# Re-timed final-norm tail in down_end: the third quarter of the columns starts earlier and its row scaling moves to the Vector engine

A Trainium2 kernel in Tile, reviewed for correctness before it was run.

## The reference

~~~python
import math
import jax, jax.numpy as jnp
from jax import lax
import numpy as np
D_MODEL = 1024
BATCH = 1
SEQ = 1024
DEPTH = 2
CHUNK = 64
LEFT_CHUNKS = 8
BAND = LEFT_CHUNKS + 1
ATTN_HEAD_DIM = 64
ATTN_HEADS = D_MODEL // ATTN_HEAD_DIM
MAX_REL = 256
DN_HEAD_DIM = 128
DN_HEADS = D_MODEL // DN_HEAD_DIM
DN_WIDTH = DN_HEADS * DN_HEAD_DIM
CONV_K = 4
D_FF = 4 * D_MODEL
EPS = 1e-6
N_MIXERS = 2
N_ATTN_LAYERS = (DEPTH + 1) // 2
N_DN_LAYERS = DEPTH // 2
kernel_name = "hybrid_chunk_attn_gated_deltanet_encoder"
def rmsnorm(x, w):
    xf = x.astype(jnp.float32)
    y = xf * lax.rsqrt(jnp.mean(xf * xf, axis=-1, keepdims=True) + EPS)
    return (y * w.astype(jnp.float32)).astype(x.dtype)
def l2norm(x):
    xf = x.astype(jnp.float32)
    return xf * lax.rsqrt(jnp.sum(xf * xf, axis=-1, keepdims=True) + EPS)
def chunked_rel_attention(h, w_qkv, rel_bias, w_o):
    B, S, _ = h.shape
    nc = S // CHUNK
    qkv = h @ w_qkv
    q, k, v = jnp.split(qkv, 3, axis=-1)
    q = q.reshape(B, S, ATTN_HEADS, ATTN_HEAD_DIM)
    k = k.reshape(B, S, ATTN_HEADS, ATTN_HEAD_DIM)
    v = v.reshape(B, S, ATTN_HEADS, ATTN_HEAD_DIM)
    pad = ((0, 0), (LEFT_CHUNKS * CHUNK, 0), (0, 0), (0, 0))
    kpad = jnp.pad(k, pad)
    vpad = jnp.pad(v, pad)
    q_off = jnp.arange(CHUNK)[:, None]
    k_off = jnp.arange(BAND * CHUNK)[None, :] - LEFT_CHUNKS * CHUNK
    dist = jnp.clip(q_off - k_off, -MAX_REL, MAX_REL) + MAX_REL
    bias = rel_bias[:, dist].astype(jnp.float32)
    scale = ATTN_HEAD_DIM ** -0.5
    def one_chunk(c):
        start = c * CHUNK
        q_c = lax.dynamic_slice_in_dim(q, start, CHUNK, axis=1)
        k_b = lax.dynamic_slice_in_dim(kpad, start, BAND * CHUNK, axis=1)
        v_b = lax.dynamic_slice_in_dim(vpad, start, BAND * CHUNK, axis=1)
        s = jnp.einsum('bqhd,bkhd->bhqk', q_c, k_b,
                       preferred_element_type=jnp.float32) * scale + bias[None]
        k_abs = start - LEFT_CHUNKS * CHUNK + jnp.arange(BAND * CHUNK)
        s = jnp.where((k_abs >= 0)[None, None, None, :], s, -jnp.inf)
        p = jax.nn.softmax(s, axis=-1).astype(v.dtype)
        return jnp.einsum('bhqk,bkhd->bqhd', p, v_b)
    o = lax.map(one_chunk, jnp.arange(nc))
    o = jnp.moveaxis(o, 0, 1).reshape(B, S, D_MODEL)
    return o @ w_o
def causal_conv(x, w):
    S = x.shape[1]
    xp = jnp.pad(x, ((0, 0), (CONV_K - 1, 0), (0, 0)))
    y = xp[:, 0:S] * w[0]
    for j in range(1, CONV_K):
        y = y + xp[:, j:j + S] * w[j]
    return y
def chunk_gated_delta_rule(q, k, v, g, beta):
    B, S, H, dk = q.shape
    dv = v.shape[-1]
    nc = S // CHUNK
    def to_chunks(t):
        t = t.astype(jnp.float32).reshape((B, nc, CHUNK, H) + t.shape[3:])
        return jnp.moveaxis(t, 3, 1)
    q, k, v, g, beta = map(to_chunks, (q, k, v, g, beta))
    gc = jnp.cumsum(g, axis=-1)
    idx = jnp.arange(CHUNK)
    incl = idx[:, None] >= idx[None, :]
    strict = idx[:, None] > idx[None, :]
    decay = jnp.exp(jnp.where(incl, gc[..., :, None] - gc[..., None, :], -jnp.inf))
    kb = k * beta[..., None]
    vb = v * beta[..., None]
    L = jnp.where(strict, jnp.einsum('bhnid,bhnjd->bhnij', kb, k) * decay, 0.0)
    M = L + jnp.eye(CHUNK, dtype=jnp.float32)
    rhs = jnp.concatenate([vb, kb * jnp.exp(gc)[..., None]], axis=-1)
    sol = lax.linalg.triangular_solve(M, rhs, left_side=True, lower=True,
                                      unit_diagonal=True)
    u, w = sol[..., :dv], sol[..., dv:]
    qk = jnp.einsum('bhnid,bhnjd->bhnij', q, k) * decay
    q_dec = q * jnp.exp(gc)[..., None]
    k_dec = k * jnp.exp(gc[..., -1:] - gc)[..., None]
    g_last = jnp.exp(gc[..., -1])
    xs = tuple(jnp.moveaxis(t, 2, 0) for t in (u, w, qk, q_dec, k_dec, g_last))
    def step(state, inp):
        u_c, w_c, qk_c, qd_c, kd_c, gl_c = inp
        v_new = u_c - jnp.einsum('bhck,bhkv->bhcv', w_c, state)
        o_c = jnp.einsum('bhck,bhkv->bhcv', qd_c, state) + jnp.einsum('bhij,bhjv->bhiv', qk_c, v_new)
        state = state * gl_c[..., None, None] + jnp.einsum('bhck,bhcv->bhkv', kd_c, v_new)
        return state, o_c
    s0 = jnp.zeros((B, H, dk, dv), jnp.float32)
    _, o = lax.scan(step, s0, xs)
    o = jnp.transpose(o, (1, 0, 3, 2, 4))
    return o.reshape(B, S, H, dv)
def gated_deltanet(h, w_in, conv_w, a_log, dt_bias, head_norm, w_o):
    B, S, _ = h.shape
    proj = h @ w_in
    qkv = proj[..., :3 * DN_WIDTH]
    z = proj[..., 3 * DN_WIDTH:4 * DN_WIDTH]
    a = proj[..., 4 * DN_WIDTH:4 * DN_WIDTH + DN_HEADS]
    b = proj[..., 4 * DN_WIDTH + DN_HEADS:]
    qkv = jax.nn.silu(causal_conv(qkv, conv_w))
    q, k, v = jnp.split(qkv, 3, axis=-1)
    q = l2norm(q.reshape(B, S, DN_HEADS, DN_HEAD_DIM)) * (DN_HEAD_DIM ** -0.5)
    k = l2norm(k.reshape(B, S, DN_HEADS, DN_HEAD_DIM))
    v = v.reshape(B, S, DN_HEADS, DN_HEAD_DIM)
    beta = jax.nn.sigmoid(b.astype(jnp.float32))
    g = -jnp.exp(a_log.astype(jnp.float32)) * jax.nn.softplus(
        a.astype(jnp.float32) + dt_bias.astype(jnp.float32))
    o = chunk_gated_delta_rule(q, k, v, g, beta)
    o = rmsnorm(o, head_norm) * jax.nn.silu(
        z.astype(jnp.float32).reshape(B, S, DN_HEADS, DN_HEAD_DIM))
    return o.reshape(B, S, DN_WIDTH).astype(h.dtype) @ w_o
def squared_relu_mlp(h, w_up, w_down):
    return jnp.square(jax.nn.relu(h @ w_up)) @ w_down
def setup_inputs(seed: int = 0) -> dict:
    key = jax.random.key(seed)
    ks = jax.random.split(key, 18)
    f32 = jnp.float32
    def nrm(k, shape, fan_in, gain=1.0):
        return jax.random.normal(k, shape, f32) * (gain * fan_in ** -0.5)
    def gains(k, shape):
        return 1.0 + 0.02 * jax.random.normal(k, shape, f32)
    NA, NB = N_ATTN_LAYERS, N_DN_LAYERS
    x = jax.random.normal(ks[0], (BATCH, SEQ, D_MODEL), f32)
    attn_norm = gains(ks[1], (NA, D_MODEL))
    attn_w_qkv = nrm(ks[2], (NA, D_MODEL, 3 * D_MODEL), D_MODEL)
    attn_rel_bias = 0.1 * jax.random.normal(ks[3], (NA, ATTN_HEADS, 2 * MAX_REL + 1), f32)
    attn_w_o = nrm(ks[4], (NA, D_MODEL, D_MODEL), D_MODEL)
    dn_norm = gains(ks[5], (NB, D_MODEL))
    dn_w_in = nrm(ks[6], (NB, D_MODEL, 4 * DN_WIDTH + 2 * DN_HEADS), D_MODEL)
    dn_conv_w = nrm(ks[7], (NB, CONV_K, 3 * DN_WIDTH), CONV_K)
    dn_a_log = jnp.log(jax.random.uniform(ks[8], (NB, DN_HEADS), f32, 1.0, 16.0))
    dt = jnp.exp(jax.random.uniform(ks[9], (NB, DN_HEADS), f32,
                                    math.log(1e-3), math.log(1e-1)))
    dn_dt_bias = dt + jnp.log(-jnp.expm1(-dt))
    dn_head_norm = gains(ks[10], (NB, DN_HEAD_DIM))
    dn_w_o = nrm(ks[11], (NB, DN_WIDTH, D_MODEL), DN_WIDTH)
    mlp_norm = gains(ks[12], (DEPTH, D_MODEL))
    mlp_w_up = nrm(ks[13], (DEPTH, D_MODEL, D_FF), D_MODEL)
    mlp_w_down = nrm(ks[14], (DEPTH, D_FF, D_MODEL), D_FF, gain=0.5)
    final_norm = gains(ks[15], (D_MODEL,))
    return {"x": x, "attn_norm": attn_norm, "attn_w_qkv": attn_w_qkv,
            "attn_rel_bias": attn_rel_bias, "attn_w_o": attn_w_o,
            "dn_norm": dn_norm, "dn_w_in": dn_w_in, "dn_conv_w": dn_conv_w,
            "dn_a_log": dn_a_log, "dn_dt_bias": dn_dt_bias, "dn_head_norm": dn_head_norm,
            "dn_w_o": dn_w_o, "mlp_norm": mlp_norm, "mlp_w_up": mlp_w_up,
            "mlp_w_down": mlp_w_down, "final_norm": final_norm}
def reference(x, attn_norm, attn_w_qkv, attn_rel_bias, attn_w_o,
              dn_norm, dn_w_in, dn_conv_w, dn_a_log, dn_dt_bias, dn_head_norm, dn_w_o,
              mlp_norm, mlp_w_up, mlp_w_down, final_norm):
    for i in range(DEPTH):
        j = i // N_MIXERS
        if i % N_MIXERS == 0:
            x = x + chunked_rel_attention(rmsnorm(x, attn_norm[j]), attn_w_qkv[j],
                                          attn_rel_bias[j], attn_w_o[j])
        else:
            x = x + gated_deltanet(rmsnorm(x, dn_norm[j]), dn_w_in[j], dn_conv_w[j],
                                   dn_a_log[j], dn_dt_bias[j], dn_head_norm[j], dn_w_o[j])
        x = x + squared_relu_mlp(rmsnorm(x, mlp_norm[i]), mlp_w_up[i], mlp_w_down[i])
    return rmsnorm(x, final_norm)
_drawn_inputs = setup_inputs
def setup_inputs(seed=0):
    import zlib
    import numpy as np
    out = dict(_drawn_inputs(seed))
    spreads = {}
    factors = {'attn_norm': 8.0,
     'attn_rel_bias': 5.131,
     'dn_norm': 3.475,
     'dn_head_norm': 16.223,
     'mlp_norm': 3.303,
     'final_norm': 8.173}
    for name, (base, spread) in spreads.items():
        noise = np.random.default_rng([zlib.crc32(name.encode()), seed]).standard_normal(out[name].shape)
        drawn = base * np.exp(spread * noise) if base else spread * noise
        out[name] = __import__('jax').numpy.asarray(drawn.astype(out[name].dtype))
    for name, factor in factors.items():
        out[name] = (out[name] * factor).astype(out[name].dtype)
    return out
~~~

## The kernel before

This version passed the check below.

Parts that the change does not touch are left out, as marked.

~~~python
from contextlib import ExitStack
import concourse.bass as bass
import concourse.tile as tile
from concourse import mybir
from concourse.masks import make_identity
F32 = mybir.dt.float32
F32R = mybir.dt.float32r
I32 = mybir.dt.int32
AF = mybir.ActivationFunctionType
ALU = mybir.AluOpType
AX = mybir.AxisListType
PSUM = bass.MemoryType.PSUM
DRAM = bass.MemoryType.DRAM
P = 128
D = 1024
S = 1024
KT = D // P
HB = 512
BIG = 1.0e30
EPS = 1e-6
LAG = 2
FILL = 2
ET = mybir.EngineType
ENG = {ET.Activation, ET.DVE, ET.Pool, ET.PE}
SUMS = ("t1", "t2", "t3", "t4")
RAWS = ("11", "21", "22")
RAW = ((0, 0), (1, 0), (1, 1))
NAMES = ("11", "t2", "21", "t3", "t1", "t4", "22")
PRIORITY = {"dn_scans": 0, "dn_decays": 2, "dn_blocks": 3, "dn_solves": 0.5, "dn_inverses": 2,
            "dn_prep_values": 4, "dn_prep_queries": 5, "dn_loads": 2, "dn_outs": 7}
LATE = {5: 2, 6: 1, 7: 0}
ATT = (3, 2, 0.5, 1, 1, 0.7, 0.6)
RINGS = {"pt": 2, "po": 2, "sp": 1, "pr": 6, "bias": 3, "thi": 4, "tlo": 3, "oh": 1, "ot": 2}
ENGINES = {"dn_solves": ("vector",), "dn_decays": ("scalar",)}
POOLED = (4, 5, 6, 7)
# ... lines 36 to 55 left out
class Pools:
    def __init__(self, first, tags, second):
        self.first, self.tags, self.second = first, tags, second
    def tile(self, *args, tag, **more):
        return (self.first if tag in self.tags else self.second).tile(*args, tag=tag, **more)
ORD0 = (0, 1, 4, 6, 3, 5, 7, 2)
ORD1 = (1, 0, 3, 2, 5, 4, 7, 6)
BESIDE = {18: "as", 19: "as", 20: "ash", 21: "as00h", 22: "0" * 9 + "ash", 23: "0ash", 24: "0as000", 25: "as0h", 26: "as", 27: "xas0", 28: "as",
          29: "as", 30: "as", 31: "aso1"}
TAIL = "0111s2" + "1" * 8 + "2" * 10 + "20" + "1" * 8 + "2" * 8
G = {'u_first':64,'u_second':1,'u_other':0,'u_last':0, 'm_order': 8, 'load': 2.0, 'dload': 2.0, 'dload0': 2.0, 'att0': 3, 'att1': 2, 'att2': 0.5, 'att3': 1, 'att4': 1, 'att5': 0.7, 'att6': 0.6, 'abias': 5, 'aw': 6, 'arl': 4, 'dn_scans': 0, 'dn_decays': 2, 'dn_blocks': 3, 'dn_solves': 0.5, 'dn_inverses': 2, 'dn_prep_values': 4, 'dn_prep_queries': 5, 'dn_loads': 2, 'dn_outs': 7, 'dw': 8, 'drl': 6, 'dgates': 0.5, 'devac': 1, 'dkeys': 4, 'sl_gates': 5.1, 'sl_load': 3.2, 'sl_solve': 9.0, 'sl_inv': 5.0, 'sl_inv2': 3.0, 'sl_u12': 3.0, 'sl_keys': 2.6, 'sl_bias': 3.0, 'sl_kdup': 2.5, 'sl_front': 0.3, 'sl_split': 0.3, 'sl_out': 0.3, 'sl_od': 2.5, 'sl_arl': 1.0, 'sl_drl': 1.0, 'c_pe': 0.3, 'c_other': 0.15, 'c_small': 0.12}
class Clock:
# ... lines 68 to 75 left out
    def cost(self, engine, op, args, more):
# ... lines 77 to 92 left out
        if engine == "gpsimd":
            return 0.25 + n / 1200 if op == "tensor_scalar" else 0.15 + n / 470
        t = 0.1 + n / 1220 + 0.09 * any(hasattr(more.get(x), "shape") for x in ("scale", "bias"))
        for f, table in ((AF.Exp, 0), (AF.Silu, 1)):
            if args[2] == f and self.table != table:
# ... lines 98 to 100 left out
    def spend(self, engine, op, args, more):
        start = max(self.at[engine], self.now)
        if self.by not in (None, engine):
            start = max(start, self.end)
        elif self.by == "vector" and (self.cost(engine, op, args, more) < 0.3 or op == "tensor_reduce"):
            start += G["c_small"]
        self.at[engine] = start + self.cost(engine, op, args, more)
# ... lines 108 to 149 left out
class Trunk:
    def __init__(self, ctx, tc, a, phases=5):
        self.tc, self.nc, self.a = tc, tc.nc, a
        nc = self.nc
        self.const = ctx.enter_context(tc.tile_pool(name="const", bufs=1))
        self.wp = ctx.enter_context(tc.tile_pool(name="wp", bufs=2))
        self.hp = ctx.enter_context(tc.tile_pool(name="hp", bufs=1))
        self.sm = ctx.enter_context(tc.tile_pool(name="sm", bufs=2))
        self.dr = ctx.enter_context(tc.tile_pool(name="dr", bufs=1, space=DRAM))
        self.np = ctx.enter_context(tc.tile_pool(name="np", bufs=1))
        self.acc = ctx.enter_context(tc.tile_pool(name="acc", bufs=2, space=PSUM))
        self.n = 0
        self.wq = nc.sync
        self.const.tile([P, 32], F32, name="room0", tag="room0")
        self.ident = self.const.tile([P, P], F32, name="ident")
        make_identity(nc, self.ident)
        self.ones = self.const.tile([P, 1], F32, name="ones")
        nc.vector.memset(self.ones, 1.0)
        self.norms = self.const.tile([P, 5, KT], F32, name="norms")
        nc.scalar.dma_start(self.norms, a["norms"])
        self.const.tile([P, 16], F32, name="room1", tag="room1")
        self.sm.tile([P, 24], F32, name="room2", tag="room2", bufs=1)
# ... lines 172 to 174 left out
    def split(self, hi, lo, src):
        self.nc.scalar.activation(hi, src, AF.Copy)
        self.nc.vector.tensor_tensor(lo, src, hi.bitcast(F32), ALU.subtract)
    def load_w(self, src):
        raw = self.wp.tile([P, KT, P], F32, name=self.nm("wraw"), tag="wraw")
        self.wq.dma_start(raw, src)
        hi = self.wp.tile([P, KT, P], F32R, name=self.nm("whi"), tag="whi")
        lo = self.wp.tile([P, KT, P], F32R, name=self.nm("wlo"), tag="wlo")
        self.nc.scalar.activation(hi, raw, AF.Copy)
        self.nc.vector.tensor_tensor(lo, raw, hi.bitcast(F32), ALU.subtract)
        return hi, lo
# ... lines 186 to 197 left out
    def bank(self):
        return self.acc.tile([P, HB], F32, name=self.nm("acc"), tag="acc")
    def nt(self):
        return self.np.tile([P, HB], F32, name=self.nm("nt"), tag="nt", bufs=3)
# ... lines 202 to 212 left out
    def rsqrt_steps(self, v, n, who=""):
        nc = self.nc
        sm = self.d1 if who else self.sm
        t = sm.tile([P, n], I32, name=self.nm("rt"), tag="rt" + who, bufs=2)
        y = sm.tile([P, n], F32, name=self.nm("ry"), tag="ry" + who, bufs=4)
        u = sm.tile([P, n], F32, name=self.nm("ru"), tag="ru" + who, bufs=2)
# ... lines 219 to 234 left out
    def inv_rms(self, h, s, aux, square=False):
# ... lines 236 to 240 left out
        v = self.sm.tile([P, n], F32, name=self.nm("rv"), tag="rv")
        nc.vector.tensor_scalar(v, ps[:, :n], 1.0 / D, EPS, ALU.mult, ALU.add)
        r = self.rsqrt(v, n)
        if square:
            r2 = self.sm.tile([P, n], F32, name=self.nm("r2"), tag="r2")
# ... lines 246 to 248 left out
    def inv_rms2(self, sums):
# ... lines 250 to 254 left out
        v = self.sm.tile([P, 8], F32, name=self.nm("rv"), tag="rv")
# ... lines 256 to 258 left out
    def row_bcast(self, col, dst, aux):
# ... lines 260 to 265 left out
        if dst is not None:
            nc.scalar.activation(dst, ps[:, : n * P], AF.Copy)
        return ps[:, : n * P]
    def square_sum(self, x, k, h, s, tmp):
# ... lines 270 to 277 left out
    def scale_split(self, x, w, part):
        nc = self.nc
        hi, lo = part
        nc.scalar.activation(hi, x, AF.Copy, scale=w)
        nc.vector.scalar_tensor_tensor(lo, x, w, hi.bitcast(F32), ALU.mult, ALU.subtract)
    def ap_bank(self):
        return self.ap.tile([P, HB], F32, name=self.nm("aux"), tag="aux")
    def sqt(self):
        return self.ap.tile([P, HB], F32, name=self.nm("sqt"), tag="sqt")
    def ssum(self):
        s = self.np.tile([P, S], F32, name=self.nm("ssum"), tag="ssum")
        return s[:, :HB], s[:, HB:]
    def new_R(self):
        return self.np.tile([P, S], F32, name=self.nm("R"), tag="R")
    def prep(self, which):
        rhs, sums = self.hi_lo(), self.ssum()
        first = [True, True]
        def part(x, k, h):
            w = self.norms[:, which, k : k + 1]
            hi, lo = rhs[k][h]
            self.nc.scalar.activation(hi, x, AF.Copy, scale=w)
            more = self.square_add(x, sums[h], first, h, k % 2 == 1)
            yield
# ... lines 301 to 303 left out
        def finish():
            R = self.new_R()
# ... lines 306 to 312 left out
    def square_add(self, x, s, first, h, vector):
        nc = self.nc
        q = s if first[h] else (self.sqt() if vector else self.nt())[:, : x.shape[-1]]
        nc.scalar.activation(q, x, AF.Square)
        if first[h]:
# ... lines 318 to 329 left out
    def final_norm(self, out):
# ... lines 331 to 338 left out
        def rest(xs, c, order, scaled, room=(), bank=None):
# ... lines 340 to 345 left out
            v = self.sm.tile([P, n], F32, name=self.nm("rv"), tag="rv" if c.stop < S else "r2")
# ... lines 347 to 352 left out
            rp = self.row_bcast(self.got, r, bank or self.aux)
            if not room:
                rp = r
            yield
            for k in order:
                x = xs[k][:, c]
                y = room[k // 2][:, k % 2] if room else x
                if k in scaled and (k < KT - 1 or not room):
                    nc.gpsimd.tensor_tensor(y, x, r, ALU.mult)
                elif k in scaled:
                    nc.vector.tensor_tensor(y, x, rp, ALU.mult)
                else:
                    nc.vector.scalar_tensor_tensor(y, x, self.norms[:, 4, k : k + 1], rp, ALU.mult, ALU.mult)
                if not room:
                    nc.sync.dma_start(out[k, :, c], x)
                elif k % 2 == 0:
                    nc.sync.dma_start(out[k : k + 2, :, c].rearrange("k p c -> p k c"), room[k // 2])
                yield
        return part, rest
    def prep_up(self, xs, which, pool, xpool, spill):
# ... lines 373 to 378 left out
        def squares(k, h):
            self.square_step(xs[k][:, h * HB : (h + 1) * HB], k, sums[h], self.sqt)
        def tile_done(k):
            w = self.norms[:, which, k : k + 1]
            x0, x1 = xs[k][:, :HB], xs[k][:, HB:]
            self.scale_split(x0, w, ops["11" if k < 4 else "21"][k % 4])
# ... lines 385 to 403 left out
            if k == KT - 1:
                y0, y1 = (xpool.tile([P, HB], F32, name=self.nm("t"), tag=t) for t in ("r", "q1"))
# ... lines 406 to 415 left out
        def finish():
# ... lines 417 to 438 left out
            R = self.new_R()
            for h in range(2):
                self.row_bcast(self.got[:, 4 * h : 4 * h + 4], R[:, h * HB : (h + 1) * HB], (self.aux, self.sqt)[h])
            yield R
            for j in range(4):
# ... lines 444 to 448 left out
    def part(self, pool, tag):
        t = pool.tile([P, S], F32R, name=self.nm("xs"), tag=f"x{tag}")
        return t[:, :HB], t[:, HB:]
    def attention(self):
        nc, tc, a = self.nc, self.tc, self.a
        self.od = self.dr.tile([KT, P, S], F32, name="od")
        with ExitStack() as es:
            rhs, R = self.hi_lo(), self.new_R()
            self.pp = [es.enter_context(tc.tile_pool(name=f"pp{n}", bufs=2)) for n in range(2)]
            pb = self.pb = es.enter_context(tc.tile_pool(name="pb", bufs=2))
            self.pss = es.enter_context(tc.tile_pool(name="pss", bufs=1, space=PSUM))
            early = [self.load_w(a["w_qkv"][2 * KT])]
            xs = [self.pp[1].tile([P, S], F32, name=self.nm("x"), tag=t) for t in ("q", "khi", "klo") * 2]
            x2 = self.pp[1].tile([P, 2, S], F32, name=self.nm("x"), tag="V", bufs=1)
# ... lines 463 to 469 left out
            def tmp():
                return pb.tile([P, HB], F32, name=self.nm("xt"), tag="thi", bufs=RINGS["thi"])
            def ring(tag, width=HB, pool=self.pss, dtype=F32):
                return lambda: pool.tile([P, width], dtype, name=self.nm(tag), tag=tag, bufs=RINGS[tag])
# ... lines 474 to 482 left out
            for h in range(2):
                for k in range(KT):
                    self.scale_split(xs[k][:, h * HB : (h + 1) * HB], self.norms[:, 0, k : k + 1], rhs[k][h])
                s = sums[h]
                for k in range(KT):
# ... lines 488 to 502 left out
    def attn_run(self, banks):
# ... lines 504 to 508 left out
        def fetch(n):
            if n < len(jobs):
                c, p, halves = jobs[n]
                raw[n] = self.wp.tile([P, KT, P], F32, name=self.nm("wraw"), tag="wraw")
                src = self.a["w_oa"][p] if c == "o" else self.a["w_qkv"][KT * "qkv".index(c) + p]
                nc.sync.dma_start(raw[n], src)
        def weights(n):
            hi = self.wp.tile([P, KT, P], F32R, name=self.nm("whi"), tag="whi")
            lo = self.wp.tile([P, KT, P], F32R, name=self.nm("wlo"), tag="wlo")
# ... lines 518 to 573 left out
    def place(self, c, p, hd=0):
        key = c, p, hd
        if key not in self.heads:
            pool = self.pp[p % 2]
            if c == "V":
                self.heads[key] = pool.tile([P, S // P, 2, P], F32R, name=self.nm("V"), tag="V", bufs=1)
            else:
                self.heads[key] = pool.tile([P, S], F32R, name=self.nm(c), tag=c)
        return self.heads[key]
    def attn_evac(self, c, p, h, ps, ring):
# ... lines 584 to 592 left out
        if c == "q":
            for hd, own, oth in halves:
                nc.scalar.activation(self.place("q", p, hd)[own, s], t[own], AF.Copy, scale=-0.125)
            yield
            for hd, own, oth in halves:
# ... lines 598 to 600 left out
            yield
        elif c == "k":
            for hd, own, oth in halves:
                self.high(self.place("khi", p, hd)[own, s], t[own])
# ... lines 605 to 613 left out
        else:
            V = self.place("V", p)
# ... lines 616 to 671 left out
    def attn_front(self, n, p, hd, i, size, w, sp2, sp, pr, k0, last):
        nc = self.nc
        yield from self.sleep(G["sl_front"])
        m = self.sm.tile([P, 1], F32, name=self.nm("mx"), tag="mx", bufs=5)
# ... lines 676 to 686 left out
        sm = self.sm.tile([P, 1], F32, name=self.nm("sx"), tag="sx", bufs=5)
        nc.scalar.activation(pr[:, :size], pr[:, :size], AF.Exp, bias=m, scale=-1.0, accum_out=sm)
        yield
        rs = self.sm.tile([P, 1], F32, name=self.nm("rs"), tag="rs", bufs=5)
# ... lines 691 to 730 left out
    def attn_values(self):
        nc = self.nc
        for n, (p, hd, t0) in enumerate(self.attn_groups()):
# ... lines 734 to 736 left out
            while not last:
                yield from self.until("chunk", n, ci)
                use, thi, tlo, last = self.heads.pop(("chunk", n, ci))
                V = self.place("V", p)
# ... lines 741 to 810 left out
    def out_proj(self, w, rhs, xs, done, finish, weights):
# ... lines 812 to 819 left out
        for m, h in order:
# ... lines 821 to 825 left out
            if m < KT - 1:
                beside(2 + (m in (1, 2)))
            elif h == 0:
                beside(2)
            nc.vector.tensor_tensor(
# ... lines 831 to 835 left out
            if (m, h) == (KT - 1, 0):
                last = done(m)
                next(last)
                beside(8)
            elif h == 1 and m < KT - 1:
                todo.append(done(m))
            if (m, h) == (KT - 1, 0):
# ... lines 843 to 860 left out
    def high(self, hi, src):
        self.nc.scalar.activation(hi, src, AF.Copy)
    def psub(self, out, x, y):
        self.nc.gpsimd.tensor_tensor(out, x, y, ALU.subtract)
# ... lines 865 to 870 left out
    def up_weights(self, i, n, ap, A):
        raw = []
        for j in range(2):
            t = self.wp.tile([P, KT, P], F32, name=self.nm("wraw"), tag="wraw")
# ... lines 875 to 878 left out
        S1, S2, S3 = (ap.tile([P, 4, P], F32, name=self.nm("s"), tag=f"a{m}") for m in range(3))
        A["s1"], A["s2"], A["s3"] = (
            [ap.tile([P, 4, P], F32R, name=self.nm("a" + z), tag=f"a{3 + 2 * m + y}")
             for y, z in enumerate(("hi", "lo"))] for m in range(3))
        w0, w1 = ([self.wp.tile([P, KT, P], F32R, name=self.nm("w" + z), tag="w" + z) for z in ("hi", "lo")]
# ... lines 884 to 909 left out
    def combine(self, n, g, mp, gt, first):
        nc = self.nc
        t = {z: mp.tile([P, S], F32, name=self.nm("c"), tag=f"x{4 * (n % 2) + k}") for k, z in enumerate(SUMS)}
# ... lines 913 to 945 left out
    def first_up_weights(self, i, ap, ex, A, more):
        w0 = [ex.tile([P, KT, P], F32R, name=self.nm("w" + z), tag=f"x{n}") for n, z in enumerate(("hi", "lo"))]
        raw = [ex.tile([P, KT, P], F32, name=self.nm("wraw"), tag=f"x{2 + n}") for n in range(2)]
# ... lines 949 to 954 left out
        S1, S2, S3 = (ap.tile([P, 4, P], F32, name=self.nm("s"), tag=f"a{m}") for m in range(3))
        A["s1"], A["s2"], A["s3"] = (
            [ap.tile([P, 4, P], F32R, name=self.nm("a" + z), tag=f"a{3 + 2 * m + y}")
# ... lines 958 to 979 left out
        w1 = [self.wp.tile([P, KT, P], F32R, name=self.nm("w" + z), tag="w" + z) for z in ("hi", "lo")]
# ... lines 981 to 986 left out
    def up(self, i, ops, ap, mp, pp, gr, gt, finish, A, second, first, tail):
        nc = self.nc
        R, room, wait, last = None, [], [], 4 * KT // 2 - 1
        sums, rest, g_of = iter(()), iter(()), {}
        def put(m, h, c, t=None):
            s = slice(h * HB, (h + 1) * HB)
            g = room.pop(0)
            room.append(g)
            if t is not None:
                nc.vector.tensor_tensor(g, c, t, ALU.add)
# ... lines 997 to 1000 left out
            if (m % 2, h) in RAW:
                nc.scalar.dma_start(gr[m // 2, RAW.index((m % 2, h))], g)
            elif m // 2 >= last - 1:
                nc.scalar.dma_start(gr[m // 2, 3], g)
        for n in range(last + 1):
            nxt, more = {}, iter(())
            if n == 0:
                nxt, more = second
            elif n < last:
                more = self.up_weights(i, n + 1, ap, nxt)
            X = self.bank()
            Y, Z = (pp.tile([P, HB], F32, name=self.nm(z), tag=z) for z in "yz")
# ... lines 1013 to 1015 left out
            def copy(ps):
                t = self.nt()
                nc.scalar.activation(t, ps, AF.Copy)
                return t
            keep = {}
# ... lines 1021 to 1031 left out
            if n == 0:
# ... lines 1033 to 1036 left out
                V = self.bank()
# ... lines 1038 to 1045 left out
                R = next(finish)
# ... lines 1047 to 1052 left out
                room = list(self.ssum()) + [mp.tile([P, HB], F32, name=self.nm("g"), tag=t) for t in ("r", "q1")]
# ... lines 1054 to 1088 left out
    def down_weights(self, i, b, u, ap, A, keep=False, start=False):
        raw = self.wp.tile([P, 4, 2, P], F32, name=self.nm("wraw"), tag="wraw")
        self.wq.dma_start(raw, self.a["w_down"][i, b, u])
        yield
        hi, lo = (self.wp.tile([P, 4, 2, P], F32R, name=self.nm("w" + z), tag="w" + z) for z in ("hi", "lo"))
# ... lines 1094 to 1098 left out
        if start:
            s31 = ap.tile([P, 2, 2, P], F32, name=self.nm("s"), tag="a0")
            s2 = ap.tile([P, 2, P], F32, name=self.nm("s"), tag="a1")
# ... lines 1102 to 1106 left out
            A["s2"] = tuple(ap.tile([P, 2, P], F32R, name=self.nm("a"), tag=f"a{4 + n}") for n in range(2))
            h31, l31 = (ap.tile([P, 2, 2, P], F32R, name=self.nm("a"), tag=f"a{2 + n}") for n in range(2))
# ... lines 1109 to 1126 left out
        else:
            s31 = ap.tile([P, 2, 2, P], F32, name=self.nm("s"), tag="a0")
            s2 = ap.tile([P, 2, P], F32, name=self.nm("s"), tag="a1")
# ... lines 1130 to 1137 left out
        else:
            A["s2"] = tuple(ap.tile([P, 2, P], F32R, name=self.nm("a"), tag=f"a{4 + n}") for n in range(2))
# ... lines 1140 to 1147 left out
        else:
            h31, l31 = (ap.tile([P, 2, 2, P], F32R, name=self.nm("a"), tag=f"a{2 + n}") for n in range(2))
# ... lines 1150 to 1163 left out
    def first_rows(self, mp, gr, gt, ops):
# ... lines 1165 to 1172 left out
        r = mp.tile([P, 2, HB], F32, name=self.nm("r"), tag="x7")
# ... lines 1174 to 1188 left out
    def late_sums(self, mp, gr, gt):
# ... lines 1190 to 1192 left out
        s = self.np.tile([P, S], F32, name=self.nm("ssum"), tag="ssum")
        hi = [mp.tile([P, HB], F32, name=self.nm("r"), tag=t) for t in ("r", "q1")]
# ... lines 1195 to 1221 left out
    def rows(self, hx, gr, gt, b, ops):
        for j in range(2):
            n = 2 * b + j
            r = {}
            for k, name in enumerate(RAWS):
                r[name] = hx.tile([P, HB], F32, name=self.nm("r"), tag=f"a{6 + k}")
# ... lines 1228 to 1241 left out
    def down(self, i, hx, mq, xs, late, gr, gt, ops, first, after, ahead, norm):
# ... lines 1243 to 1269 left out
        for n, (b, u) in enumerate(units):
            if u == 0:
# ... lines 1272 to 1276 left out
                B = ops[b % 2]
            if norm and b == 7:
                after_next, more = more, iter(())
                next(rest)
                self.down_end(i, hx, mq, xs, B, {0: A, 1: nxt}, {1: after_next}, part, norm)
                break
            x11, x12, x21, x22 = (xs[2 * u + m][:, h * HB : (h + 1) * HB] for m in range(2) for h in range(2))
            X = self.bank()
            Y, Z = (mq.tile([P, HB], F32, name=self.nm(z), tag=z) for z in "yz")
# ... lines 1286 to 1309 left out
            if n + 2 < len(units):
                more = self.down_weights(i, *units[n + 2], hx, nxt, bool(norm) and n + 2 >= 28)
                next(more)
        while ready or doing:
# ... lines 1314 to 1316 left out
    def down_end(self, i, hx, mq, xs, B, A, W, part, norm):
# ... lines 1318 to 1330 left out
        next(W[2])
        half, odd = (1, 4, 6, 3, 5, 7), (1, 3, 5, 7)
        room = [x.bitcast(F32).rearrange("p (k c) -> p k c", k=2) for t in ("10", "41", "51", "01")
                for x in self.part(self.hp, t)]
        norms = [norm(xs, slice(0, HB), ORD0, half), norm(xs, slice(HB, HB + HB // 2), ORD1, odd, room[:4], self.sqt),
                 norm(xs, slice(HB + HB // 2, S), ORD1, odd, room[4:])]
        for n, (c, p, t) in enumerate(order):
            u = "abcd".index(c)
            z, l, r, start, end, m, h = what[p]
            if start:
                banks[z, u] = self.bank() if z == "x" or p == "5" and u > 1 else \
                    mq.tile([P, HB], F32, name=self.nm(z), tag=z)
# ... lines 1343 to 1346 left out
            for what_next in BESIDE.get(n, "sa"):
                if what_next in "012":
                    next(norms[int(what_next)])
                elif what_next == "o":
                    for k in odd:
                        x = xs[k][:, HB:]
                        self.nc.scalar.activation(x, x, AF.Copy, scale=self.norms[:, 4, k : k + 1])
                elif what_next == "x":
                    self.nc.scalar.activation(xs[7][:, :HB], xs[7][:, :HB], AF.Copy, scale=self.norms[:, 4, 7:8])
                elif what_next == "h":
                    k = half[min(n - 20, 4)]
                    self.nc.scalar.activation(xs[k][:, :HB], xs[k][:, :HB], AF.Copy, scale=self.norms[:, 4, k : k + 1])
                elif what_next == "o":
                    k = odd[n - 24]
                    self.nc.scalar.activation(xs[k][:, HB:], xs[k][:, HB:], AF.Copy, scale=self.norms[:, 4, k : k + 1])
                elif what_next == "s":
                    for g in pending:
                        next(g)
# ... lines 1365 to 1368 left out
                else:
# ... lines 1370 to 1373 left out
                    if n >= 18:
# ... lines 1375 to 1377 left out
                        ready = []
        for what_next in TAIL:
            (next(pending[0]) if what_next == "s" else next(norms[int(what_next)]))
    def block(self, i, rhs, x, w, which, after, done=None, ahead=iter(()), norm=None):
        tc = self.tc
        gr = self.dr.tile([2 * KT, 4, P, HB], F32, name=f"gr{i}")
        gt = self.dr.tile([2 * KT, 4, P, S], F32, name=f"gt{i}")
        xd = self.dr.tile([KT, P, S], F32, name=f"xd{i}")
        with tc.tile_pool(name=f"xa{i}", bufs=1) as xa, tc.tile_pool(name=f"xb{i}", bufs=1) as xb, \
                tc.tile_pool(name=f"hx{i}", bufs=1) as hx, tc.tile_pool(name=f"ex{i}", bufs=1) as ex, \
                tc.tile_pool(name=f"mb{i}", bufs=1, space=PSUM) as self.ap, \
                tc.tile_pool(name=f"yz{i}", bufs=2, space=PSUM) as yz:
# ... lines 1390 to 1393 left out
            A = {}
# ... lines 1395 to 1397 left out
            B = [{n: [None, None] for n in NAMES} for _ in range(2)]
# ... lines 1399 to 1423 left out
            with tc.manual_schedule(engines=ENG):
# ... lines 1425 to 1427 left out
                self.down(i, hx, yz, got["xs"], late(), gr, gt, B,
                          (got["A"], iter(()), got["next"], got["more"]),
                          after, ahead, norm)
                if done:
                    done(got["xs"])
    def deltanet(self, rhs, finish):
        tc = self.tc
        with ExitStack() as es:
            self.tpp = es.enter_context(tc.tile_pool(name="tp", bufs=2, space=PSUM))
            self.sc = es.enter_context(tc.tile_pool(name="sc", bufs=2, space=PSUM))
            self.dq = es.enter_context(tc.tile_pool(name="dq", bufs=1))
            self.d1 = es.enter_context(tc.tile_pool(name="d1", bufs=1))
            self.db = es.enter_context(tc.tile_pool(name="db", bufs=2))
            self.drhs, self.finish = rhs, finish
            self.aux = lambda: self.tpp.tile([P, HB], F32, name=self.nm("tp"), tag="tp")
            rings = {
                "tp": Ring(2, self.aux), "acc": Ring(2, self.bank), "nt": Ring(3, self.nt),
                "s1": Ring(2, lambda: self.sc.tile([P, P], F32, name=self.nm("s1"), tag="s1")),
                "s2": Ring(2, lambda: self.sc.tile([P, P], F32, name=self.nm("s2"), tag="s2"))}
            for t, n in (("xp", 2), ("cy", 2), ("cz", 2)):
                rings[t] = Ring(n, lambda t=t, n=n: self.db.tile([P, 64 + HB], F32, name=self.nm(t), tag=t, bufs=n))
# ... lines 1449 to 1504 left out
    def dn_ahead(self):
        H = 8
# ... lines 1507 to 1512 left out
        def fetch(n):
            if n < len(jobs):
                c, h = jobs[n]
                raw[n] = self.wp.tile([P, KT, P], F32, name=self.nm("wraw"), tag="wraw")
                self.nc.sync.dma_start(
                    raw[n], self.a["w_od"][h] if c == "o" else self.a["w_in"][8 * "qkvz".index(c) + h])
        def weights(n):
            hi = self.wp.tile([P, KT, P], F32R, name=self.nm("whi"), tag="whi")
            lo = self.wp.tile([P, KT, P], F32R, name=self.nm("wlo"), tag="wlo")
# ... lines 1522 to 1529 left out
        def first():
            nc = self.nc
            ab = self.wp.tile([P, KT, P], F32, name=self.nm("wraw"), tag="wraw")
# ... lines 1533 to 1538 left out
            self.wab = w = self.wp.tile([P, KT, P], F32R, name=self.nm("whi"), tag="whi")
# ... lines 1540 to 1548 left out
    def dn_run(self):
        nc = self.nc
        self.og = self.dr.tile([8, P, S], F32, name="og")
        jobs, panel, weights = self.jobs, self.panel, self.weights
        gates = self.dn_gates()
        next(gates)
        for odd in range(2):
            self.add(G["dn_decays"], self.dn_decays(odd))
            self.add(G["dn_scans"] + odd / 10, self.dn_scans(odd))
        for task in (self.dn_loads, self.dn_blocks, self.dn_solves, self.dn_prep_values,
                     self.dn_prep_queries, self.dn_inverses, self.dn_outs):
# ... lines 1560 to 1563 left out
        for n, (c, h) in enumerate(jobs):
# ... lines 1565 to 1569 left out
            if c == "o":
                self.mark("dense")
                self.out_ahead(h, hi, lo, [[("reload", 0, k)] for k in range(KT)])
                continue
            for half in range(2):
                ps = self.dense_bank()
                if n == len(jobs) - 3 and half:
                    self.add(G["drl"], self.dn_reload())
                for k in range(KT):
                    xh, xl = self.drhs[k][half]
                    for m, (w, x) in enumerate(((hi, xh), (hi, xl), (lo, xh))):
                        nc.tensor.matmul(ps, w[:, k], x, start=(k == m == 0), stop=(k == KT - 1 and m == 2))
                        self.turn()
                if n == half == 0:
                    self.R = next(self.finish)
                    self.dn_ab_out()
                    self.add(G["dgates"], gates)
                self.add(G["devac"], self.dn_evac(c, h, half, ps))
        self.finish_tasks()
        return self.orhs
# ... lines 1590 to 1597 left out
    def whole(self, tag):
        return self.dq.tile([P, S], F32, name=self.nm(tag), tag=tag)
    def bcast(self, dst, row):
        self.nc.sync.dma_start(dst, row.rearrange("(o n) -> o n", o=1).broadcast_to([P, S]))
    def dn_gates(self):
        nc, a, rhs = self.nc, self.a, self.drhs
        d1, db = self.d1, self.db
        NQ = 64
        self.convw = d1.tile([P, 24, 4], F32, name="convw")
        nc.sync.dma_start(self.convw, a["conv_w"])
        self.hnorm = d1.tile([P, 1], F32, name="hnorm")
        nc.sync.dma_start(self.hnorm, a["head_norm"])
        gk = d1.tile([NQ, 2], F32, name="gk")
        nc.sync.dma_start(gk, a["gk"])
        self.rk = d1.tile([P, 8, 8], F32, name="rk")
        self.kd = self.dr.tile([8, P, S], F32, name="kd")
        self.ud = self.dr.tile([2, P, 32, 32], F32, name="ud")
        self.u12 = self.dr.tile([8, 2, 32, 8, 32], F32, name="u12")
        d1.tile([P, 16], F32, name="room3")
        self.Zh = []
        for n in range(2):
            z = d1.tile([P, 8, P], F32, name=f"Zh{n}")
            nc.gpsimd.memset(z, 0.0)
            self.Zh.append(z)
        self.vn = [[d1.tile([P, P], F32, name=f"vn{o}{e}") for e in range(2)] for o in range(2)]
# ... lines 1623 to 1625 left out
        self.qks = [d1.tile([P, 8, P], F32, name=f"qk{n}") for n in range(2)]
# ... lines 1627 to 1630 left out
        abd = self.abd
        room = [self.whole(t).rearrange("p (n t) -> p n t", t=P) for t in ("kn", "qT")]
        used = []
        def t64(name):
            used.append(name)
            return room[(len(used) - 1) // 8][:NQ, (len(used) - 1) % 8]
        av, bv = t64("av"), t64("bv")
        nc.sync.dma_start(av, abd[0:8].rearrange("h (p t) -> (h p) t", t=P))
        nc.sync.dma_start(bv, abd[8:16].rearrange("h (p t) -> (h p) t", t=P))
        d1.tile([P, 40], F32, name="room4")
        nea = d1.tile([NQ, 1], F32, name="nea")
        mask = d1.tile([P, P], F32, name="mask")
# ... lines 1643 to 1651 left out
        nc.vector.scalar_tensor_tensor(y, x, -1.0, x, ALU.mult, ALU.max)
        nc.scalar.activation(be, bv, AF.Exp, scale=-1.0)
        nc.scalar.activation(y, y, AF.Exp, scale=-1.0)
        yield
        yield
# ... lines 1657 to 1685 left out
        rows = self.dr.tile([3, NQ, P], F32, name="grows")
# ... lines 1687 to 1690 left out
        gl = self.gl = d1.tile([P, 8, 16], F32, name="gl")
        gld = self.dr.tile([NQ, 2], F32, name="gld")
# ... lines 1693 to 1696 left out
        self.decay = self.dr.tile([8, P, 8, 64], F32, name="decay")
# ... lines 1698 to 1706 left out
        self.cols = d1.tile([P, 4, 8, 8], F32, name="gcols")
# ... lines 1708 to 1712 left out
    def dn_ab(self):
# ... lines 1714 to 1720 left out
        for ps, t in zip(self.abp, self.abt):
            self.nc.scalar.activation(t[:16], ps[32:48], AF.Copy)
    def dn_ab_out(self):
        nc = self.nc
        ab = self.whole("vT")[:16]
        self.abd = self.dr.tile([16, S], F32, name="abd")
# ... lines 1727 to 1732 left out
    def dn_loads(self):
        yield from self.until("rows")
        for h in range(8):
# ... lines 1736 to 1740 left out
            self.mark("load", h)
    def dn_decays(self, odd):
        nc = self.nc
        yield from self.until("rows")
        for h in range(odd, 8, 2):
            yield from self.until("load", h)
            if h < 2:
# ... lines 1748 to 1773 left out
    def dn_out_of(self, c, h):
        if c == "k":
            if h % 4 < 2:
                return self.db.tile([P, S], F32, name=self.nm("k"), tag="vb")
            if h % 2 == 0:
                self.kpair = self.db.tile([P, 2, S], F32, name=self.nm("k"), tag="WQ")
            return self.kpair[:, h % 2]
        if c == "z":
            return self.db.tile([P, S], F32, name=self.nm("zT"), tag="zT")
        return self.whole(c + "T")
    def dn_evac(self, c, h, half, ps):
        nc = self.nc
        s = slice(half * HB, (half + 1) * HB)
        if c == "z":
            if half == 0:
                if h == 1:
                    yield from self.until("solve", 1)
# ... lines 1791 to 1800 left out
        else:
            w = self.convw[:, 8 * "qkv".index(c) + h]
            xp = yield from self.take("xp")
            if half == 0:
                nc.vector.memset(xp[:, 0:3], 0.0)
            else:
# ... lines 1807 to 1813 left out
            y, z = yt[:, :HB], zt[:, :HB]
            nc.scalar.activation(y, xp[:, 3 : 3 + HB], AF.Copy, scale=w[:, 3:4])
            nc.scalar.activation(z, xp[:, 1 : 1 + HB], AF.Copy, scale=w[:, 1:2])
            yield
            if c == "k" and h in POOLED:
                nc.gpsimd.tensor_tensor(z, y, z, ALU.add)
                yield
                nc.scalar.activation(y, xp[:, 0:HB], AF.Copy, scale=w[:, 0:1])
                nc.vector.scalar_tensor_tensor(z, xp[:, 2 : 2 + HB], w[:, 2:3], z, ALU.mult, ALU.add)
            else:
# ... lines 1824 to 1829 left out
            yield
            if half == 0:
                for need in self.dn_room(c, h):
                    yield from self.until(*need)
# ... lines 1834 to 1838 left out
            self.silu_at = self.clock.at["scalar"]
        if half == 1:
            self.mark(c, h)
    def l2_sums(self, x, scale, v):
        nc = self.nc
        squares = yield from self.take("nt", 2)
# ... lines 1845 to 1852 left out
        yield
        nc.vector.tensor_scalar(v, ps[:, :8], EPS, 1.0 / (scale * scale), ALU.add, ALU.mult)
        self.give("tp", ps)
        yield
# ... lines 1857 to 1860 left out
    def dn_blocks(self):
        nc, db = self.nc, self.db
        for h in range(8):
# ... lines 1864 to 1868 left out
            U = db.tile([P, 8, P], F32, name=self.nm("U"), tag="kd")
# ... lines 1870 to 1888 left out
    def dn_solves(self):
        nc, db = self.nc, self.db
        for g in range(2):
            fu = (self.dq, db)[g].tile([P, 32, 32], F32, name=self.nm("fu"), tag=("kbg", "zT")[g])
            Z = db.tile([P, 32, 32], F32, name=self.nm("fz"), tag="o")
# ... lines 1894 to 1897 left out
            nb = self.sm.tile([P, 32], F32, name=self.nm("fnb"), tag="fnb")
            v = self.sm.tile([P, 32], F32, name=self.nm("frt"), tag="frt")
# ... lines 1900 to 1925 left out
            tmp = self.np.tile([P, S], F32, name=self.nm("ft"), tag="ssum")
# ... lines 1927 to 1932 left out
            zd = self.dr.tile([P, 32, 32], F32, name=self.nm("zd"))
            xd = self.dr.tile([P, 32, 32], F32, name=self.nm("xd"))
            nc.sync.dma_start(zd, Z)
            X = tmp.rearrange("p (i c) -> p i c", c=32)
# ... lines 1937 to 1944 left out
    def dn_inverse(self, h):
        nc, db = self.nc, self.db
        Z = self.Zh[h % 2]
        X = self.dq.tile([P, 8, 32], F32, name=self.nm("xa"), tag="xa")
        U12 = self.dq.tile([P, 8, 32], F32, name=self.nm("ua"), tag="ua")
        for e in range(2):
            nc.sync.dma_start(U12[64 * e : 64 * e + 32], self.u12[h, e])
        nbr = self.sm.tile([P, 8], F32, name=self.nm("nbr"), tag="nbr")
# ... lines 1953 to 2009 left out
    def dn_prep_keys(self):
        nc, db, cols = self.nc, self.db, self.cols
        for h in range(8):
# ... lines 2013 to 2016 left out
            ck = self.sm.tile([P, 2, 8], F32, name=self.nm("ck"), tag="ck")
# ... lines 2018 to 2026 left out
            kbg = self.dq.tile([P, 8, P], F32, name=self.nm("kbg"), tag="kbg")
            kd = db.tile([P, 8, P], F32, name=self.nm("kd"), tag="kd")
# ... lines 2029 to 2039 left out
    def dn_prep_queries(self):
        nc, db = self.nc, self.db
        for h in range(8):
            yield from self.until("q", h)
            qT = self.heads.pop(("q", h))
            dc = self.dq.tile([P, HB], F32, name=self.nm("dc"), tag="dc").rearrange("p (q t) -> p q t", t=64)
# ... lines 2046 to 2050 left out
            v = self.d1.tile([P, 8], F32, name=self.nm("lv"), tag="lvq", bufs=2)
# ... lines 2052 to 2075 left out
            WQ = db.tile([P, 8, 4, 64], F32, name=self.nm("WQ"), tag="WQ")
# ... lines 2077 to 2083 left out
    def dn_prep_values(self):
        nc, db = self.nc, self.db
        for h in range(8):
# ... lines 2087 to 2091 left out
            vb = db.tile([P, 8, P], F32, name=self.nm("vb"), tag="vb")
# ... lines 2093 to 2125 left out
    def dn_scans(self, odd):
        nc, db = self.nc, self.db
        for h in range(odd, 8, 2):
# ... lines 2129 to 2132 left out
            o = self.heads["o", h] = db.tile([P, 8, P], F32, name=self.nm("o"), tag="o")
            st = None
            for c in range(16):
# ... lines 2136 to 2154 left out
                if c < 15:
                    nst = db.tile([P, P], F32, name=self.nm("st"), tag=f"st{odd}")
# ... lines 2157 to 2182 left out
    def dn_out(self, h, q0, q1):
        nc = self.nc
        o = self.heads["o", h]
        v, w = (self.sm.tile([P, 8], F32, name=self.nm("ov"), tag=t) for t in ("ov", "ow"))
# ... lines 2187 to 2258 left out
    def run(self, out, phases=5):
        nc = self.nc
        rhs = self.attention()
        xd = self.dr.tile([KT, P, S], F32, name="xd")
# ... lines 2263 to 2281 left out
    def load_x(self, pool, src, which=range(KT)):
        xs = []
        for k in which:
            x = pool.tile([P, S], F32, name=self.nm("x"), tag=f"x{k}")
# ... lines 2286 to 2313 left out
_SHAPE = (1, 1024, 1024)
def kernel(**inputs):
# ... lines 2316 to 2320 left out
    for name, arr in layout(inputs).items():
        arrays[f"in_{name}_dram"] = arr
        args[name] = nc.dram_tensor(
            f"in_{name}_dram", arr.shape, mybir.dt.from_np(arr.dtype), kind="ExternalInput").ap()
    out = nc.dram_tensor("out_0_dram", (KT, P, S), F32, kind="ExternalOutput").ap()
# ... lines 2326 to 2330 left out
~~~

## The change

The change shortens the end of the kernel, where the last down-projection products overlap with the final RMS norm. The norm of columns 512 to 767 now starts at step 29 instead of step 31, so its reciprocal-root chain hides behind the remaining matmuls. That quarter no longer uses pre-scaled rows: it passes `()` for `scaled`, so Vector applies weight and row factor in one instruction. The ScalarE pre-scaling marked "o" shrinks to the last quarter, an unreachable second "o" branch is removed, and `TAIL` is reordered to match.

~~~diff
--- before.py
+++ after.py
@@ -60,10 +60,10 @@
         return (self.first if tag in self.tags else self.second).tile(*args, tag=tag, **more)
 ORD0 = (0, 1, 4, 6, 3, 5, 7, 2)
 ORD1 = (1, 0, 3, 2, 5, 4, 7, 6)
 BESIDE = {18: "as", 19: "as", 20: "ash", 21: "as00h", 22: "0" * 9 + "ash", 23: "0ash", 24: "0as000", 25: "as0h", 26: "as", 27: "xas0", 28: "as",
-          29: "as", 30: "as", 31: "aso1"}
-TAIL = "0111s2" + "1" * 8 + "2" * 10 + "20" + "1" * 8 + "2" * 8
+          29: "1as", 30: "11as11", 31: "11as11o"}
+TAIL = "111s211" + "2" * 11 + "1" * 6 + "0" + "2" * 8
 G = {'u_first':64,'u_second':1,'u_other':0,'u_last':0, 'm_order': 8, 'load': 2.0, 'dload': 2.0, 'dload0': 2.0, 'att0': 3, 'att1': 2, 'att2': 0.5, 'att3': 1, 'att4': 1, 'att5': 0.7, 'att6': 0.6, 'abias': 5, 'aw': 6, 'arl': 4, 'dn_scans': 0, 'dn_decays': 2, 'dn_blocks': 3, 'dn_solves': 0.5, 'dn_inverses': 2, 'dn_prep_values': 4, 'dn_prep_queries': 5, 'dn_loads': 2, 'dn_outs': 7, 'dw': 8, 'drl': 6, 'dgates': 0.5, 'devac': 1, 'dkeys': 4, 'sl_gates': 5.1, 'sl_load': 3.2, 'sl_solve': 9.0, 'sl_inv': 5.0, 'sl_inv2': 3.0, 'sl_u12': 3.0, 'sl_keys': 2.6, 'sl_bias': 3.0, 'sl_kdup': 2.5, 'sl_front': 0.3, 'sl_split': 0.3, 'sl_out': 0.3, 'sl_od': 2.5, 'sl_arl': 1.0, 'sl_drl': 1.0, 'c_pe': 0.3, 'c_other': 0.15, 'c_small': 0.12}
 class Clock:
     def __init__(self):
         self.at = {"tensor": 0.0, "vector": 0.0, "scalar": 0.0, "gpsimd": 0.0}
@@ -1331,9 +1331,9 @@
         next(W[2])
         half, odd = (1, 4, 6, 3, 5, 7), (1, 3, 5, 7)
         room = [x.bitcast(F32).rearrange("p (k c) -> p k c", k=2) for t in ("10", "41", "51", "01")
                 for x in self.part(self.hp, t)]
-        norms = [norm(xs, slice(0, HB), ORD0, half), norm(xs, slice(HB, HB + HB // 2), ORD1, odd, room[:4], self.sqt),
+        norms = [norm(xs, slice(0, HB), ORD0, half), norm(xs, slice(HB, HB + HB // 2), ORD1, (), room[:4], self.sqt),
                  norm(xs, slice(HB + HB // 2, S), ORD1, odd, room[4:])]
         for n, (c, p, t) in enumerate(order):
             u = "abcd".index(c)
             z, l, r, start, end, m, h = what[p]
@@ -1348,18 +1348,15 @@
                 if what_next in "012":
                     next(norms[int(what_next)])
                 elif what_next == "o":
                     for k in odd:
-                        x = xs[k][:, HB:]
+                        x = xs[k][:, HB + HB // 2 :]
                         self.nc.scalar.activation(x, x, AF.Copy, scale=self.norms[:, 4, k : k + 1])
                 elif what_next == "x":
                     self.nc.scalar.activation(xs[7][:, :HB], xs[7][:, :HB], AF.Copy, scale=self.norms[:, 4, 7:8])
                 elif what_next == "h":
                     k = half[min(n - 20, 4)]
                     self.nc.scalar.activation(xs[k][:, :HB], xs[k][:, :HB], AF.Copy, scale=self.norms[:, 4, k : k + 1])
-                elif what_next == "o":
-                    k = odd[n - 24]
-                    self.nc.scalar.activation(xs[k][:, HB:], xs[k][:, HB:], AF.Copy, scale=self.norms[:, 4, k : k + 1])
                 elif what_next == "s":
                     for g in pending:
                         next(g)
                     pending = fresh + [part(*r) for r in ready]
~~~

## The check

The check is the build for the chip, then a run in the instruction-level simulator with its race detector on. The run must end, and the outputs must be finite and agree with the reference within bounds. The ways it can end:

A. it passes
B. a data race: two accesses to the same memory (SBUF, PSUM or DRAM) that nothing orders, a PSUM bank conflict among them
C. a semaphore race: a wait that different increments can meet, or an increment or clear that is not ordered with a wait and can change what the wait sees
D. deadlock or hang: instructions wait on each other for ever, whether the build finds the cycle, the simulator stops, or the run times out
E. NaN or inf turns up in an output or on the way
F. wrong values: finite, but they differ from the reference by more than the check allows
G. a read of memory that was never written or still holds another tile's data, or an access out of bounds
H. the build refuses the kernel: no space, an operand or instruction that the hardware rules do not allow, or a check of the builder such as low-precision accumulation
I. the chip stops the program with an error

## The review, before the run

The norms are generators driven by bare `next(norms[int(what_next)])` calls, one per digit in `BESIDE` and `TAIL`. Nothing drains them afterwards. The digit counts are therefore part of correctness, and they come first.

**Steps needed.** The loop in `rest` yields once per `k`, so it takes eight steps after Y setup yields. In the old version:
- Norm 0 gets 2+9+1+4+1+1 = 18 in `BESIDE` (keys 21, 22, 23, 24, 25, 27), plus 2 in `TAIL` ("0111s2" and "20"), which is 20.
- Norm 1 gets 1 + 3 + 8 + 8 = 20.
- Norm 2 gets 1 + 10 + 1 + 8 = 20.

A further call on a finished generator would raise StopIteration, and too few calls would leave rows unwritten. The old version passed, so Y + 8 = 20 and Y = 12. The scale order agrees: "h" at 23 scales k=3 before call 17, "h" at 25 scales k=5 before call 18, and "x" at 27 scales k=7 before call 19.

**Steps given now.**
- Norm 1: 1 (key 29) + 4 (key 30) + 4 (key 31) + 3 + 2 + 6 = 20. Correct.
- Norm 2: 1 + 11 + 8 = 20. Correct.
- Norm 0: the 18 in `BESIDE` are unchanged, but `"111s211" + "2" * 11 + "1" * 6 + "0" + "2" * 8` holds a single "0". The total is 19.

Call 13 handles the first entry of `ORD0 = (0, 1, 4, 6, 3, 5, 7, 2)`, so call 19 handles k=7. The body for k=2 never runs. Norm 0 has no `room`, so each row has its own `nc.sync.dma_start(out[k, :, c], x)`. For k=2 and c = 0:512 that DMA is never issued. `out[2, :, 0:512]`, 128 × 512 elements or 1/16 of the output, stays unwritten. No shown code writes it otherwise. This is the place that deserves the least trust.

**Scaling against the "o" narrowing.** Norm 1 with `scaled=()` takes the `scalar_tensor_tensor` branch for every k, with weight `self.norms[:, 4, k : k + 1]`. "o" now touches only `HB + HB // 2 :`, so the weight is applied once in each quarter. Norm 2 still has `odd`, and "o" precedes its bodies. Safe.

**Removed branch.** The second `elif what_next == "o"` could never be reached. Safe.

**Shared `self.got`.** Norm 1 finishes its 12 setup calls (1+4+4+3) before the first "2". Norm 0 finished setup at step 23. No generator overwrites another's value.

**PSUM.** Norm 1's `rp` sits in the single `sqt` slot and is now made before the tail "s". If that last part still holds an `sqt` square, PE waits for the add. The add does not wait for `rp`, so there is no cycle. A cycle would need "s" itself to open a new `sqt` tile. That body is not shown, so a small risk of deadlock remains.

**Sums complete at step 29.** Starting norm 1 there requires the squares of columns 512:768 to have been traced by step 28. The order table is not shown. The split into quarters, with the last part left for the tail "s", makes this plausible. If it is wrong, those columns carry finite but wrong factors.

**Output staging.** `ORD1` writes the odd k before the even k, and the DMA fires on even k, so both halves of `room[k // 2]` are written before it. The output DMA's operands and shapes are as before. Tile orders the accesses, so no race is expected.

**Result.** No instruction reads the missing region, so the run should end normally. Never-written memory is NaN in the simulator, so the finite check on the output should fail. If the output buffer started as zeros it would be a value mismatch instead.

Chances: A 4%, B 2%, C 1%, D 6%, E 66%, F 15%, G 4%, H 2%, I 0%.

Forecast: E.

## The result

The version produced NaN or inf.

~~~text
output 0 (1, 1024, 1024): relative error nan (under 2e-2 is asked for); farthest at (0, 0, 256): nan for -4.610901832580566; 65536 of 1048576 elements are not finite
~~~

## Why

The fault is one missing `0` in the schedule strings. The final norm is three generators in `norms`, and each digit met in `BESIDE` or `TAIL` makes one bare `next(norms[int(what_next)])` call. After the `TAIL` loop `down_end` ends, so nothing runs a generator to its end. A row that gets no call is never computed or stored.

**How many calls are needed.** The loop `for k in order:` in `rest` yields once per row, which makes eight calls after the setup. In the version before, each generator got exactly 20:
- norm 0: 2+9+1+4+1+1 = 18 in `BESIDE` and 2 in `TAIL`, from `"0111s2"` and `"20"`;
- norm 1: 1+3+8+8;
- norm 2: 1+10+1+8.

That version passed. A surplus call would have raised StopIteration and a shortfall would have left rows out, so 20 is the exact need: 12 for setup and 8 for rows.

**How many calls are made now.** Norm 1 gets 9 in `BESIDE` and 3+2+6 in `TAIL`, which is 20. Norm 2 gets 1+11+8 = 20. Norm 0 keeps its 18 in `BESIDE`, but `TAIL = "111s211" + "2" * 11 + "1" * 6 + "0" + "2" * 8` gives it only one more. Its total is 19.

**What is lost.** Norm 0 runs with `ORD0 = (0, 1, 4, 6, 3, 5, 7, 2)` over `slice(0, HB)`. Call 13 does k=0, call 19 does k=7, and call 20 would have done k=2. Norm 0 has no `room`, so that call would also have issued `nc.sync.dma_start(out[k, :, c], x)`. Without it `out[2, :, 0:512]` is never written, and the simulator fills unwritten memory with NaN.

**The message agrees to the element.** The region holds 128 × 512 = 65536 values, the count the tool reports. Feature 256 is k=2, partition 0, and position 0 is the first column of `c`. So (0, 0, 256) is the first element of the missing tile. The overall error is `nan` because those elements enter it.

**Repair.** No repair is shown. The smallest one that the evidence supports is one more `0`, for instance:

`TAIL = "111s211" + "2" * 11 + "1" * 6 + "00" + "2" * 8` (not run)

Norm 0 then gets 20 calls and the k=2 row is computed and stored, so the missing store is issued. At that point norm 2 has had 1+11 = 12 calls, the same number it had had at norm 0's last call in the version that passed (1+10+1). The late place is therefore not new for that call.

The other edits have nothing to do with the NaN: the `()` for norm 1's `scaled`, the narrower slice under "o", the removal of the unreachable second "o" branch, and the earlier start of norm 1.

**Not settled.** With the relative error at `nan`, the run does not show whether the finite 983040 elements are within 2e-2. The earlier start of norm 1 and its new scaling are thus known only to give finite values.

## On a chip

It would do harm on a chip too, because the DMA for `out[2, :, 0:512]` is never issued, so that sixteenth of the output would keep whatever the buffer held before. This rests on the code; nothing shown says what the buffer would hold, so the result there might be finite and wrong instead of NaN.

## The review in hindsight

The review was right in cause, place and letter. The deciding step was to treat the digit counts as part of correctness and to fix the required number from the version that passed: "The old version passed, so Y + 8 = 20 and Y = 12." That gave the setup length although part of `rest` is left out above.

Counting every digit again then showed "The total is 19", and `ORD0` turned the missing call into a named tile. Its size, "128 × 512 elements", is the tool's 65536. The cross-check against the "h" and "x" scalings at keys 23, 25 and 27 agrees with that call numbering. It speaks against a shorter setup, in which k=5 would be multiplied before its scaling, but it would not exclude a longer one.

The choice of E over F rested on the simulator's NaN fill, and the review said what would have made it F.

## What to carry to other kernels

When generators are advanced by hand from a schedule string, count the calls to each one before and after every edit of the string. Where a surplus call would raise StopIteration, the last call does work that the check sees, and the edit does not alter the number of yields, a version that passed gives the number needed, even when part of the generator is not in view. If the last call is the one that stores a row, one call too few can build and run to the end, as here, and leave that tile unwritten. When the check reports non-finite elements, compare their count and first index with the tile sizes, since they can name the missing store directly.
